# A change to a kernel

A Trainium2 kernel in Tile. Each change is traced through the code before it is run; then its result is given, and at the end why.

## The inputs

From the reference program:

~~~python
D_MODEL = 1024
BATCH = 1
SEQ = 1024
DEPTH = 1
DEC_BATCH = 1
DEC_SEQ = 64
PAST_LEN = 256
CHUNK = 64
Q_BLOCK = 128
HEAD_DIM = 64
FOX_HEADS = 4
DIFF_HEADS = 4
DIFF_DK = 32
DIFF_DV = 64
SB_HEADS = 4
GDN_HEADS = 4
GDN_DK = 64
GDN_DV = 64
CONV_WIDTH = 4
GDN_CHUNK = CHUNK
N_BRANCH = 4
BRANCH_W = 256
D_FF = -(-(8 * D_MODEL) // (3 * 256)) * 256
EPS = 1e-6
GDN_CONV_CH = GDN_HEADS * (2 * GDN_DK + GDN_DV)
FOX_COLS = 3 * FOX_HEADS * HEAD_DIM + FOX_HEADS
DIFF_COLS = 2 * DIFF_HEADS * 2 * DIFF_DK + DIFF_HEADS * DIFF_DV
SB_COLS = 3 * SB_HEADS * HEAD_DIM
GDN_COLS = GDN_CONV_CH + 2 * GDN_HEADS + GDN_HEADS * GDN_DV
GATE_COLS = N_BRANCH * D_MODEL
N_IN = FOX_COLS + DIFF_COLS + SB_COLS + GDN_COLS + GATE_COLS
SPLITS = (FOX_COLS, FOX_COLS + DIFF_COLS, FOX_COLS + DIFF_COLS + SB_COLS, FOX_COLS + DIFF_COLS + SB_COLS + GDN_COLS)
F32 = jnp.float32
kernel_name = 'hybrid_streaming_encoder_step'
_first_inputs = setup_inputs
_narrow_inputs = setup_inputs
~~~

The reference program's inputs, by name, type and shape:

~~~text
x_prompt: float32 [1, 1024, 1024]
x_sample: float32 [1, 64, 1024]
cache_fox_k: float32 [1, 1, 256, 4, 64]
cache_fox_v: float32 [1, 1, 256, 4, 64]
cache_fox_logf: float32 [1, 1, 256, 4]
cache_diff_k: float32 [1, 1, 256, 4, 64]
cache_diff_v: float32 [1, 1, 256, 4, 64]
cache_sb_k: float32 [1, 1, 256, 4, 64]
cache_sb_v: float32 [1, 1, 256, 4, 64]
state_gdn: float32 [1, 1, 4, 64, 64]
state_gdn_conv: float32 [1, 1, 3, 768]
norm1_g: float32 [1, 1024]
w_in: float32 [1, 1024, 7436]
b_fox_f: float32 [1, 4]
diff_lq1: float32 [1, 32]
diff_lk1: float32 [1, 32]
diff_lq2: float32 [1, 32]
diff_lk2: float32 [1, 32]
diff_subln_g: float32 [1, 64]
gdn_conv_w: float32 [1, 4, 768]
gdn_a_log: float32 [1, 4]
gdn_dt_bias: float32 [1, 4]
gdn_norm_g: float32 [1, 64]
w_branch: float32 [1, 4, 256, 1024]
w_out: float32 [1, 1024, 1024]
norm2_g: float32 [1, 1024]
w_ffn_gate: float32 [1, 1024, 2816]
w_ffn_up: float32 [1, 1024, 2816]
w_ffn_down: float32 [1, 2816, 1024]
final_norm_g: float32 [1024]
~~~

## The kernel

This version passes the check below. Parts that the changes do not touch are left out, as marked.

~~~python
import math
from contextlib import ExitStack
import concourse.bass as bass
import concourse.tile as tile
from concourse import mybir
from concourse.masks import make_identity
from concourse._compat import with_exitstack
F16 = mybir.dt.float16
BF16 = mybir.dt.bfloat16
F32 = mybir.dt.float32
AF = mybir.ActivationFunctionType
ALU = mybir.AluOpType
AX = mybir.AxisListType
PSUM = bass.MemoryType.PSUM
P = 128
D = 1024
KD = D // P
SEQ, SMP, PAST = 1024, 64, 256
T = SEQ + SMP
NT = 9
NH = 4
BW = 256
DFF = 2816
KF = DFF // P
EPS = 1e-6
OFF_FOX, OFF_DIFF, OFF_SB, OFF_GDN, OFF_GATE = 0, 772, 1540, 2308, 3340
OFF_ABZ = OFF_GDN + 768
PIECES = [(0, 364), (364, 364), (728, 360)]
WS = 32.0
IWS = 1.0 / WS
PS = 1024.0
IPS = 1.0 / PS
BIG = 1e30
LAM_INIT = 0.8 - 0.6 * math.exp(0.0)
HT = T // 2
GROUPS = (2, 4, 4, 4, 4, 4)
HSLOT = 6
PAIRED = (8, 0, 4, 1, 5, 2, 6, 3, 7)
QORD = (7, 6, 5, 4, 3, 2, 8, 1, 0)
FILL_SB, FILL_FOX, FILL_DIFF, FILL_GDN = 0.0143, 0.006, 0.0155, 8
def rows(t):
    return P if t < 8 else SMP
@with_exitstack
def tile_hybrid_encoder(ctx, tc, i, o):
    nc = tc.nc
    act, vec, gps, pe, sync = nc.scalar, nc.vector, nc.gpsimd, nc.tensor, nc.sync
    def acopy(out, in_, scale=1.0):
        return act.activation(out, in_, AF.Copy, scale=scale)
    def stt(out, in0, s, in1, op0, op1):
        return vec.scalar_tensor_tensor(out=out, in0=in0, scalar=s, in1=in1, op0=op0, op1=op1)
    def tt(out, in0, in1, op, eng=None):
        return (eng or vec).tensor_tensor(out=out, in0=in0, in1=in1, op=op)
    def ts(out, in0, s1, s2, op0, op1=None, eng=None):
        if op1 is None:
            return (eng or vec).tensor_scalar(out=out, in0=in0, scalar1=s1, scalar2=None, op0=op0)
        return (eng or vec).tensor_scalar(out=out, in0=in0, scalar1=s1, scalar2=s2, op0=op0, op1=op1)
    def bc(ap, shape):
        return ap.to_broadcast(shape)
    cp = ctx.enter_context(tc.tile_pool(name="const", bufs=1))
    gs_ = ExitStack()
    gs = gs_.enter_context(tc.tile_pool(name="gs", bufs=1, side="right"))
    up = ctx.enter_context(tc.tile_pool(name="u", bufs=1))
    wp = ctx.enter_context(tc.tile_pool(name="w", bufs=2, reuse_waits="tile"))
    pp_ = ExitStack()
    pp = pp_.enter_context(tc.tile_pool(name="ps", bufs=1, space=PSUM))
    def pd(name="pd"):
        return pp.tile([P, 512], F32, tag="d", name=name, bufs=2)
    def psc(name="psc"):
        return pp.tile([P, 512], F32, tag="s", name=name, bufs=3)
    def pso(name="pso"):
        return pp.tile([P, 512], F32, tag="o", name=name, bufs=1)
    def pgd(name="pgd"):
        return pp.tile([P, 512], F32, tag="g", name=name, bufs=2)
    ident = gs.tile([P, P], F32, name="ident")
    make_identity(nc, ident)
    identb = gs.tile([P, P], BF16, name="identb")
    vec.tensor_copy(identb, ident)
    mh = cp.tile([P, 1], F32, name="mh")
    vec.memset(mh, -0.5)
    mhb = gs.tile([P, 64], F32, name="mhb")
    vec.memset(mhb, -0.5)
    def afsel(t, cols, cm, base, op, fill):
        gps.affine_select(out=t, in_=t, compare_op=op, fill=fill, base=base, pattern=cols, channel_multiplier=cm)
    mk_fox = gs.tile([P, P], BF16, name="mk_fox")
    mk_sb = gs.tile([P, P], BF16, name="mk_sb")
    mk_diff = gs.tile([P, P], BF16, name="mk_diff")
# ... lines 87 to 91 left out
    vec.memset(mk_diff[0:64, 64:128], -BIG)
    def load_unit(parts, n, kk=8):
        with tc.high_priority():
            return load_unit_(parts, n, kk, wt("wh"), wt("wl"))
# ... lines 96 to 98 left out
    def wt(tag):
        pool = wp
        if w3:
            nwt[tag] = nwt.get(tag, 0) + 1
            if nwt[tag] % 3 == 0:
                pool = w3[0]
        return pool.tile([P, 8 * BW], F16, tag=tag, name=tag, bufs=2 if pool is wp else 1)
    def load_unit_(parts, n, kk, wh, wl, w32t=None):
        wh, wl = (a.rearrange("p (k c) -> p k c", k=8) for a in (wh, wl))
        for k0 in range(0, kk, 4):
            kn = min(4, kk - k0)
            w32 = w32t() if w32t else wp.tile([P, 4, BW], F32, tag="w32", name="w32", bufs=3)
# ... lines 111 to 121 left out
    def gemm_b(ps, n, xh, xl, tok, wu, N, ks=None):
        wh, wl = wu
        K = wh.shape[1] if ks is None else ks
        for k in range(K):
            a = xh[:, k, tok:tok + n]
            b = xl[:, k, tok:tok + n]
            pe.matmul(ps[:n, :N], lhsT=a, rhs=wh[:, k, :N], start=(k == 0), stop=False)
            pe.matmul(ps[:n, :N], lhsT=a, rhs=wl[:, k, :N], start=False, stop=False)
            pe.matmul(ps[:n, :N], lhsT=b, rhs=wh[:, k, :N], start=False, stop=(k == K - 1))
    def gemm_2(ps, n, xh, xl, tok, wa, wb, N):
        for k in range(KD):
            for x, q in ((xh, 0), (xh, 1), (xl, 0)):
                for h, w in enumerate((wa, wb)):
                    pe.matmul(ps[h * n:h * n + n, :N], lhsT=x[:, k, tok:tok + n], rhs=w[q][:, k, :N],
                              start=(k == 0 and x is xh and q == 0), stop=(k == KD - 1 and x is xl))
    def gemm_a(ps, wu, m0, xh, xl, off, n, K):
        wh, wl = wu
        for k in range(K):
            a = wh[:, k, m0:m0 + P]
            b = wl[:, k, m0:m0 + P]
            pe.matmul(ps[:, :n], lhsT=a, rhs=xh[:, k, off:off + n], start=(k == 0), stop=False)
            pe.matmul(ps[:, :n], lhsT=a, rhs=xl[:, k, off:off + n], start=False, stop=False)
            mm = pe.matmul(ps[:, :n], lhsT=b, rhs=xh[:, k, off:off + n], start=False, stop=(k == K - 1))
        return mm
    def rms_to(pool, xt, n, g_bc, outh, outl, tok):
        u32 = pool.tile([P, D], F32, tag="nu", name="u32", bufs=2)
        ss = pool.tile([P, 1], F32, tag="nss", name="ss", bufs=3)
        act.activation(u32[:n], xt[:n], AF.Square, accum_out=ss[:n])
        rs = pool.tile([P, 1], F32, tag="nrs", name="rs", bufs=3)
# ... lines 151 to 163 left out
    def xrows(t):
        return xp[t * P:(t + 1) * P] if t < 8 else xs
# ... lines 166 to 169 left out
    sp = sp_.enter_context(tc.tile_pool(name="sp", bufs=1, side="right", reuse_waits="tile"))
    pj = pj_.enter_context(tc.tile_pool(name="pj", bufs=1, side="right", reuse_waits="tile"))
    wa = wa_.enter_context(tc.tile_pool(name="wa", bufs=1, side="right", reuse_waits="tile"))
    u1 = up.tile([P, 2, KD, T], F16, tag="u", name="u1")
    uh, ul = u1[:, 0], u1[:, 1]
    with tc.tile_pool(name="n1", bufs=1, reuse_waits="tile") as n1:
        g1 = n1.tile([P, D], F32, name="g1")
        xts = []
        with tc.high_priority():
            for t in range(NT):
                xt = n1.tile([P, D], F32, tag="xt", name="xt", bufs=6)
                early = sync.dma_start(xt[:rows(t)], xrows(t))
                xts.append(xt)
                if t == 0:
                    sync.dma_start(g1, i["norm1_g"][0].partition_broadcast(P))
                    wua = load_unit_([(w_in, 0, OFF_ABZ, 264), (w_in, 0, OFF_FOX + 768, 4)], 268, 8,
                                     *(wa.tile([P, 8 * 268], F16, name="wa" + q) for q in "hl"),
                                     lambda: wa.tile([P, 4, 268], F32, tag="wa32", name="wa32", bufs=2))
# ... lines 188 to 192 left out
    KW = SEQ + PAST + SMP
    kd_ = {b: tc.dram_tile([KW, 1024 if b == "diff" else 512], F16, name="kd_" + b) for b in ("sb", "fox", "diff")}
    vd = {b: tc.dram_tile([KW, 512], F16, name="vd_" + b) for b in ("sb", "fox", "diff")}
    od = {b: tc.dram_tile([2, P, 2, T], F16, name="od_" + b) for b in ("sb", "fox")}
    gtd = {b: tc.dram_tile([D, T], F32, name="gtd_" + b) for b in ("sb", "fox", "diff", "gdn")}
    for b in ("diff", "gdn"):
        od[b] = tc.dram_tile([T, 512], F16, name="od_" + b)
    abf = gs.tile([P, NT, 12], F32, name="abf")
    vec.memset(abf, 0.0)
    gsm = gs.tile([P, 8], F32, name="gsm")
# ... lines 203 to 206 left out
    nega = gs.tile([P, 4], F32, name="nega")
    with tc.issue_after(early.ins):
        sync.dma_start(nega, i["gdn_a_log"][0].partition_broadcast(P))
    gnb = gs.tile([P, 64], F32, name="gnb")
# ... lines 211 to 213 left out
    wu = wua
    for t in range(NT):
        n = rows(t)
        ps = pd()
# ... lines 218 to 220 left out
        vec.tensor_scalar(out=abf[:n, t, 0:8], in0=ps[:n, 0:8], scalar1=IWS, scalar2=None, op0=ALU.mult)
        vec.tensor_scalar(out=abf[:n, t, 8:12], in0=ps[:n, 264:268], scalar1=IWS, scalar2=None, op0=ALU.mult)
        zt = pj.tile([P, BW], F32, tag="ev32", name="zt", bufs=4)
        acopy(zt[:n], ps[:n, 8:264], 0.5 * IWS)
        hp_.__exit__(None, None, None)
        zh = pj.tile([P, BW], F32, tag="ev32", name="zh", bufs=4)
# ... lines 227 to 232 left out
    fa = gs.tile([P, NT, 8], F32, name="fa")
    tt(fa[:, :, 0:4], abf[:, :, 8:12], bc(gsm[:, None, 0:4], [P, NT, 4]), ALU.add)
    tt(fa[:, :, 4:8], abf[:, :, 0:4], bc(gsm[:, None, 4:8], [P, NT, 4]), ALU.add)
    spl = gs.tile([P, NT, 8], F32, name="spl")
# ... lines 237 to 239 left out
    lf = gs.tile([P, NT + 2, 4], F32, name="lf")
    stt(lf[:, 0:NT], fa[:, :, 0:4], 0.0, spl[:, :, 0:4], ALU.min, ALU.subtract)
    gg = gs.tile([P, NT, 4], F32, name="gg")
# ... lines 243 to 245 left out
    beta = gs.tile([P, NT, 4], F32, name="beta")
# ... lines 247 to 254 left out
    cmp_ = cm_.enter_context(tc.tile_pool(name="cm", bufs=1, side="right", reuse_waits="tile"))
    cc_ = cmp_.tile([NH, 2, SEQ + PAST + SMP], F32, name="cc_")
    cT, cS = cc_[:, 0], cc_[:, 1]
    for t0, cols in (((0, 1, 2, 3), 0), ((4, 5, 6, 7), 512), ((9, 10, 8), 1024)):
        ps = psc("pct")
# ... lines 260 to 265 left out
    z4 = cmp_.tile([NH, SEQ], F32, name="z4")
    vec.memset(z4, 0.0)
    vec.tensor_tensor_scan(out=cS[:, 0:SEQ], data0=cT[:, 0:SEQ], data1=z4, initial=0.0, op0=ALU.add, op1=ALU.add)
    vec.tensor_tensor_scan(out=cS[:, SEQ:], data0=cT[:, SEQ:], data1=z4[:, 0:PAST + SMP], initial=0.0,
                           op0=ALU.add, op1=ALU.add)
# ... lines 271 to 275 left out
    def krow(t):
        return t * P if t < 8 else SEQ + PAST
    def put_k(b, src, s, n, row, r0=0):
        r = slice(r0, r0 + n)
        if b == "diff":
            ks = pj.tile([P, 8, 4, 32], F16, tag="ks", name="ks", bufs=4)
# ... lines 282 to 285 left out
        else:
            ks = pj.tile([P, NH, 2, 64], F16, tag="ks", name="ks", bufs=4)
# ... lines 288 to 291 left out
    def put_v(b, src, s, n, row, r0=0):
        r = slice(r0, r0 + n)
        vs = pj.tile([P, NH, 2, 64], F16, tag="vs", name="vs", bufs=4)
        s4 = src.rearrange("p (h e) -> p h e", h=NH)
        acopy(vs[r, :, 0, :], s4, s)
        stt(vs[r, :, 1, :], s4, s, vs[r, :, 0, :], ALU.mult, ALU.subtract)
        sync.dma_start(vd[b][row:row + n], vs[r].rearrange("p h l e -> p (h l e)"))
    def put_q(b, src, n, t):
        s = -IWS if b == "fox" else IWS
        if b == "diff":
            qs = pj.tile([P, 8, 2, 2, 32], F16, tag="qs", name="qs", bufs=5)
# ... lines 303 to 306 left out
        else:
            qs = pj.tile([P, NH, 2, 2, 64], F16, tag="qs", name="qs", bufs=5)
# ... lines 309 to 315 left out
    def proj_bank():
        nproj[0] += 1
        if not wide[0]:
            return pd()
        return (psc if nproj[0] % 2 else pd)()
    def project(b):
        off = br_off[b]
# ... lines 323 to 329 left out
        for which, name in zip((1, 2), br_out[b]):
            wu = load_unit([(w_in, 0, off + which * BW, BW)], BW)
            put = put_k if which == 1 else put_v
            for j in range(2):
                c32 = pj.tile([P, BW], F32, tag="ev32", name="c32", bufs=4)
                sync.dma_start(c32, i["cache_" + name][0, 0, j * P:(j + 1) * P].rearrange("p h e -> p (h e)"))
                put(b, c32, 1.0, P, SEQ + j * P)
            for t in (8, 0, 1, 2, 3, 4, 5, 6, 7):
# ... lines 338 to 346 left out
                with tc.high_priority():
                    if r0:
                        put_q(b, ps[:n, :BW], n, t)
                    e32 = pj.tile([P, BW], F32, tag="ev32", name="e32", bufs=4)
# ... lines 351 to 358 left out
    def qgeom(t):
        if t < 8:
            return P, 0, (t + 1) * P, [(j, P) for j in range(t + 1)]
        return SMP, SEQ, PAST + SMP, [(8, P), (9, P), (10, SMP)]
    def chunks(W):
        return [(c, min(512, W - c)) for c in range(0, W, 512)]
    def p_tiles(W, n):
        nb = (W + P - 1) // P
        st = at.tile([P, 2, 1024], F16, tag="st", name="st", bufs=3)
        sv = st.rearrange("p a b -> p (a b)")[:, :2 * nb * P].rearrange("p (a b) -> p a b", a=2)
        if W % P:
            vec.memset(sv[:n, :, W:], 0.0)
        pt = at.tile([P, 16, P], F16, tag="pt", name="pt", bufs=4)
        def transpose():
            sync.dma_start_transpose(out=pt[:, 0:2 * nb, 0:n], in_=sv[:n].rearrange("p a b -> p (a b)"))
            return lambda hl, j, ks: pt[:ks, hl * nb + j, 0:n]
        return sv, transpose
    def scores(ps, n, w, q0, q1, kk, col, mask, diag):
        two = q1 is not None
        last = mask is None and not two
        pe.matmul(ps[:n, :w], lhsT=q0, rhs=kk[:, col:col + w], start=True, stop=last)
        if mask is not None:
            pe.matmul(ps[:n, diag:diag + n], lhsT=identb[:n, :n], rhs=mask[:n, :n], start=False, stop=not two)
        if two:
            pe.matmul(ps[:n, :w], lhsT=q1, rhs=kk[:, col:col + w], start=False, stop=True)
    def pv_pair(b, pair, t, n, vt, vl, pts):
        ps = pso("pv")
        nb = len(vl)
        for j, (vi, ks) in enumerate(vl):
            for q, (vh, ph) in enumerate(((0, 0), (1, 0), (0, 1))):
                for hp in range(2):
                    pe.matmul(ps[64 * hp:64 * hp + 64, :n], lhsT=vt[:ks, vi, hp, vh, :],
                              rhs=pts[hp](ph, j, ks), start=(j == 0 and q == 0), stop=(j == nb - 1 and q == 2))
        os_ = at.tile([P, 2, P], F16, tag="os", name="os", bufs=2)
        acopy(os_[:, 0, :n], ps[:, :n], IPS)
        stt(os_[:, 1, :n], ps[:, :n], IPS, os_[:, 0, :n], ALU.mult, ALU.subtract)
        gps.dma_start(od[b][pair, :, :, t * P:t * P + n], os_[:, :, :n])
    def load_kv(b, pair):
        nk = 4 if b == "diff" else 2
        kT = []
        for q in range(0, nk, 2):
            k2 = at.tile([P, 2, KW], F16, tag="k", name="kT", bufs=3)
            sync.dma_start_transpose(out=k2, in_=kd_[b][:, (pair * nk + q) * P:(pair * nk + q + 2) * P])
            kT += [k2[:, 0], k2[:, 1]]
        vt = at.tile([P, 11, 2, 2, 64], F16, tag="v", name="vt", bufs=2)
# ... lines 404 to 408 left out
    def load_q(b, pair, t, n):
        qt = at.tile([P, 4, P], F16, tag="qt", name="qt", bufs=3)
        sync.dma_start_transpose(out=qt[:, :, 0:n], in_=qd[b][t * P:t * P + n, pair * 512:(pair + 1) * 512])
        return qt
    dense, side = [], []
    debt = [0.0]
    def drain(gens, last=None):
        while gens if last is None else last in gens:
            for _ in gens[0]:
                pass
            gens.pop(0)
    def fill(us):
        debt[0] += us
        debt[0] = min(debt[0], us + 4.0)
        while dense and debt[0] > 0:
            c = next(dense[0], None)
            if c is None:
                dense.pop(0)
            else:
                debt[0] -= c
        if side and next(side[0], None) is None:
            side.pop(0)
    def attend_sb():
        for pair in range(2):
            kT, vt = load_kv("sb", pair)
            for t in QORD:
# ... lines 435 to 437 left out
                for hp in range(2):
                    z = at.tile([P, 1024], F32, tag="wk", name="z", bufs=6)
                    e = at.tile([P, 1024], F32, tag="wk", name="e", bufs=6)
                    cu = at.tile([P, 1024], F32, tag="wk", name="cu", bufs=6)
# ... lines 442 to 462 left out
    def attend_fox():
        for pair in range(2):
            kT, vt = load_kv("fox", pair)
            ckb = cb.tile([P, 2, KW], F32, tag="ckb", name="ckb", bufs=1)
            for hp in range(2):
                gps.dma_start(ckb[:, hp], ckd[2 * pair + hp].partition_broadcast(P))
            for t in QORD:
                n, kc, W, vl = qgeom(t)
                qt = load_q("fox", pair, t, n)
                pts = []
                for hp in range(2):
                    s = at.tile([P, 1024], F32, tag="wk", name="s", bufs=6)
                    mn = at.tile([P, 4], F32, tag="sm", name="mn", bufs=6)
                    for c, (c0, w) in enumerate(chunks(W)):
                        ps = psc()
                        diag = W - n - c0 if c0 + w == W else None
                        scores(ps, n, w, qt[:, 2 * hp, :n], qt[:, 2 * hp + 1, :n], kT[hp], kc + c0,
                               mk_fox if diag is not None else None, diag)
                        vec.tensor_tensor_reduce(
                            out=s[:n, c0:c0 + w], in0=ps[:n, :w], in1=ckb[:n, hp, kc + c0:kc + c0 + w], scale=0.125,
                            scalar=(3e38 if c == 0 else mn[:n, c - 1:c]), op0=ALU.add, op1=ALU.min,
                            accum_out=mn[:n, c:c + 1])
                    act.activation(s[:n, :W], s[:n, :W], AF.Exp, scale=-1.0, bias=mn[:n, c:c + 1], accum_out=mn[:n, 2:3])
                    vec.reciprocal(mn[:n, 3:4], mn[:n, 2:3])
                    ts(mn[:n, 3:4], mn[:n, 3:4], PS, None, ALU.mult)
                    sv, tr = p_tiles(W, n)
                    acopy(sv[:n, 0, :W], s[:n, :W], mn[:n, 3:4])
                    stt(sv[:n, 1, :W], s[:n, :W], mn[:n, 3:4], sv[:n, 0, :W], ALU.mult, ALU.subtract)
                    pts.append(tr())
                fill(FILL_FOX * W)
                pv_pair("fox", pair, t, n, vt, vl, pts)
    lq = gs.tile([P, 4, 32], F32, name="lq")
# ... lines 495 to 498 left out
    lam = gs.tile([P, 2], F32, name="lam")
    vec.tensor_reduce(out=lam, in_=lq[:, 0:2], op=ALU.add, axis=AX.X)
    act.activation(lam, lam, AF.Exp)
    nlam = gs.tile([P, 1], F32, name="nlam")
    stt(nlam, lam[:, 1:2], -LAM_INIT, lam[:, 0:1], ALU.add, ALU.subtract)
    gsub = gs.tile([P, 64], F32, name="gsub")
# ... lines 505 to 507 left out
    SC = 32.0 ** -0.5
    def diff_out(pair, t, n, nb, vl, vt, hp, pt, o32):
# ... lines 510 to 515 left out
        t32 = at.tile([P, 64], F32, tag="t64", name="t32", bufs=2)
# ... lines 517 to 520 left out
        sq = at.tile([P, 2, 64], F32, tag="o32", name="sq", bufs=3)
        act.activation(sq[:n], o32[:n], AF.Square)
        ss = at.tile([P, 4], F32, tag="sm", name="ssd", bufs=6)
        vec.tensor_reduce(out=ss[:n, 0:2], in_=sq[:n], op=ALU.add, axis=AX.X)
# ... lines 525 to 528 left out
        os_ = at.tile([P, 2, 2, 64], F16, tag="osd", name="osd", bufs=2)
# ... lines 530 to 533 left out
    def attend_diff():
        for pair in range(2):
            kT, vt = load_kv("diff", pair)
            for t in QORD:
                n, kc, W, vl = qgeom(t)
                nb = len(vl)
                o32 = at.tile([P, 2, 64], F32, tag="o32", name="o32", bufs=3)
                qt = load_q("diff", pair, t, n)
                for hp in range(2):
                    sm = at.tile([P, 16], F32, tag="sm16", name="sm16", bufs=4)
                    pr = []
                    ch = chunks(W)
                    for c in range(2):
                        p = at.tile([P, 1024], F32, tag="wk", name="p", bufs=6)
                        pss = []
                        for cc, (c0, w) in enumerate(ch):
                            ps = psc()
                            m = mk_diff if (t < 8 and c0 + w == W) else None
                            scores(ps, n, w, qt[:, 2 * hp + c, :n], None, kT[2 * hp + c], kc + c0, m, W - n - c0)
                            vec.tensor_reduce(out=sm[:n, 2 * c + cc:2 * c + cc + 1], in_=ps[:n, :w], op=ALU.max, axis=AX.X)
                            pss.append(ps)
                        nm = sm[:n, 4 + c:5 + c]
                        if len(ch) == 2:
                            tt(nm, sm[:n, 2 * c:2 * c + 1], sm[:n, 2 * c + 1:2 * c + 2], ALU.max)
                            ts(nm, nm, -SC, None, ALU.mult)
                        else:
                            ts(nm, sm[:n, 2 * c:2 * c + 1], -SC, None, ALU.mult)
                        for cc, (c0, w) in enumerate(ch):
                            act.activation(p[:n, c0:c0 + w], pss[cc][:n, :w], AF.Exp, scale=SC, bias=nm,
                                           accum_out=sm[:n, 6 + 2 * c + cc:7 + 2 * c + cc])
                        if len(ch) == 2:
# ... lines 565 to 582 left out
    XG = 3 + SEQ + 3 + SMP
    def gdn_project(xg):
        for u2 in range(3):
            wu = load_unit([(w_in, 0, OFF_GDN + u2 * BW, BW)], BW)
            for m in range(2):
                for off, n in PIECES:
                    ps = pd()
                    gemm_a(ps, wu, m * P, uh, ul, off, n, KD)
                    np_ = min(n, SEQ - off)
                    with tc.high_priority():
                        acopy(xg[:, 2 * u2 + m, 3 + off:3 + off + np_], ps[:, :np_], IWS)
                        if np_ < n:
                            acopy(xg[:, 2 * u2 + m, XG - SMP:], ps[:, np_:n], IWS)
# ... lines 596 to 601 left out
    eg = gs.tile([P, 2, 36], F32, name="eg")
    last_tanh = [None]
    def gdn_pass1(g1p, xg):
        ubd = g1p.tile([P, P], F32, name="ubd")
# ... lines 606 to 608 left out
        half = g1p.tile([P, 2, P], F32, name="half")
# ... lines 610 to 613 left out
        ps = pgd("pgc")
# ... lines 615 to 617 left out
        gc = g1p.tile([P, 3, 36], F32, name="gc")
        vec.tensor_copy(gc.rearrange("p a b -> p (a b)"), ps[:, 0:108])
        act.activation(eg, gc[:, 1:3], AF.Exp)
        egc = g1p.tile([P, 36], F32, name="egc")
        act.activation(egc, gc[:, 0], AF.Exp)
        ekd = g1p.tile([P, 36], F32, name="ekd")
# ... lines 624 to 627 left out
        fac = g1p.tile([P, NT, 6, NH], F32, name="fac")
# ... lines 629 to 637 left out
        gcs = g1p.tile([36, P], F32, name="gcs")
# ... lines 639 to 641 left out
        dT = g1p.tile([P, 36, 64], F32, name="dT")
        for c in range(2):
            sync.dma_start(dT[64 * c:64 * c + 64], gcd[:, c].partition_broadcast(64))
        mge = g1p.tile([P, 64], F32, name="mge")
# ... lines 646 to 648 left out
        wc = g1p.tile([P, 6, 4], F32, name="wc")
# ... lines 650 to 653 left out
        def scores_of(t, n, gt, rec2):
# ... lines 655 to 663 left out
            a32 = g1p.tile([P, NH, 64], F32, tag="a32", name="a32", bufs=1)
            n32 = g1p.tile([P, NH, 64], F32, tag="n32", name="n32", bufs=2)
# ... lines 666 to 674 left out
        for grp in range(2):
            lo = 512 * grp
            width = 512 if grp == 0 else 512 + 3 + SMP
            sT = g1p.tile([P, 6, 579], F32, tag="sT", name="sT", bufs=1)
            for j in range(6):
# ... lines 680 to 687 left out
                th = g1p.tile([P, 579], F32, tag="th", name="th", bufs=1)
# ... lines 689 to 696 left out
            for t in (range(0, 4) if grp == 0 else range(4, 9)):
# ... lines 698 to 703 left out
                nat = g1p.tile([P, 8, 64], F32, tag="nat", name="nat", bufs=2)
                acopy(nat[:n].rearrange("p a e -> p (a e)"), pa[:n])
                sq = g1p.tile([P, 8, 64], F32, tag="sqg", name="sqg", bufs=1)
                act.activation(sq[:n].rearrange("p a e -> p (a e)"), pa[:n], AF.Square)
                rr = g1p.tile([P, 8], F32, tag="rr", name="rr", bufs=2)
# ... lines 709 to 711 left out
                ff = g1p.tile([P, 6, NH], F32, tag="ff", name="ff", bufs=2)
                tt(ff[:n, 0:2], fac[:n, t, 0:2], bc(rr[:n, None, 0:4], [n, 2, NH]), ALU.mult, eng=gps)
                tt(ff[:n, 2:6], fac[:n, t, 2:6], bc(rr[:n, None, 4:8], [n, 4, NH]), ALU.mult, eng=gps)
                tv = g1p.tile([P, 6, NH, 64], F32, tag="tv", name="tv", bufs=1)
# ... lines 716 to 718 left out
                stg = g1p.tile([P, 5, NH, 2, 64], F16, tag="stg", name="stg", bufs=1)
# ... lines 720 to 726 left out
                gt = g1p.tile([P, 4, NH, P], F16, tag="gt", name="gt", bufs=2)
                sync.dma_start_transpose(out=gt.rearrange("p v h t -> p (v h) t")[:, :, 0:n],
                                         in_=stg[:n, 1:5].rearrange("p v h l e -> p (v h l e)"))
                rec1 = g1p.tile([P, 1536], F16, tag="rec1", name="rec1", bufs=1)
                rec2 = g1p.tile([P, 1536], F16, tag="rec2", name="rec2", bufs=2)
# ... lines 732 to 736 left out
                vb = g1p.tile([P, NH, 64], F32, tag="vb", name="vb", bufs=1)
# ... lines 738 to 748 left out
    def gdn_solve():
        NP = 17 * NH
        with tc.tile_pool(name="gp2", bufs=1, side="right", reuse_waits="tile") as g2p:
            X = g2p.tile([NP, 2, 32, 32], F32, name="X")
            tmp = g2p.tile([NP, 512], F32, name="tmpx")
# ... lines 754 to 772 left out
    def new_state(S32, Sh, Sl):
        acopy(Sh, S32, 16.0)
        stt(Sl, S32, 16.0, Sh, ALU.mult, ALU.subtract)
    def gdn_seq(g3):
        ttbd = []
        for q in range(2):
            a = g3.tile([P, 2, NH, P], F16, name=f"ttbd{q}")
# ... lines 780 to 782 left out
        for q in range(2):
            a = g3.tile([P, NH, 64], F32, name=f"tt32{q}")
# ... lines 785 to 788 left out
        for q in range(2):
            a = g3.tile([P, 2, NH, 64], F16, name=f"vh{q}")
            vec.memset(a, 0.0)
            vhs.append(a)
        def fresh_state():
            return (g3.tile([P, NH, 64], F16, tag="Sh", name="Sh", bufs=2),
                    g3.tile([P, NH, 64], F16, tag="Sl", name="Sl", bufs=2))
        S32p = g3.tile([P, NH, 64], F32, name="S32p")
        S32s = g3.tile([P, NH, 64], F32, name="S32s")
# ... lines 798 to 800 left out
        for t in [8] + list(range(8)):
# ... lines 802 to 808 left out
            t11 = g3.tile([P, NH, 32], F32, tag="t11", name="t11", bufs=2)
            y21 = g3.tile([P, NH, 32], F32, tag="y21", name="y21", bufs=2)
# ... lines 811 to 833 left out
            rec1 = g3.tile([P, 1536], F16, tag="rec1", name="rec1b", bufs=1)
            rec2 = g3.tile([P, 1536], F16, tag="rec2", name="rec2b", bufs=2)
# ... lines 836 to 839 left out
            qe = g3.tile([P, NH, P], F16, tag="qe", name="qe", bufs=2)
# ... lines 841 to 853 left out
            u0 = g3.tile([P, NH, 64], F32, tag="u0", name="u0", bufs=2)
            acopy(u0[:n].rearrange("p h e -> p (h e)"), pu[:n, 0:256], 16.0)
            kc = g3.tile([P, NH, P], F16, tag="kc", name="kc", bufs=2)
# ... lines 857 to 859 left out
            zt = g3.tile([P, BW], F32, tag="zt", name="ztg", bufs=2)
# ... lines 861 to 863 left out
            for c in range(nch):
# ... lines 865 to 870 left out
                S1 = g3.tile([P, NH, 64], F32, tag="S1", name="S1", bufs=2)
                tt(S1, S32, bc(e4[:, :, None], [P, NH, 64]), ALU.mult)
                vn = g3.tile([P, NH, 64], F32, tag="vn", name="vn", bufs=2)
# ... lines 874 to 898 left out
            sq = g3.tile([P, NH, 64], F32, tag="sqo", name="sqo", bufs=1)
            pov = po[:n, 0:256].rearrange("p (h e) -> p h e", h=NH)
            act.activation(sq[:n], pov, AF.Square)
            ss = g3.tile([P, NH], F32, tag="sso", name="sso", bufs=2)
            vec.tensor_reduce(out=ss[:n], in_=sq[:n], op=ALU.add, axis=AX.X)
            ts(ss[:n], ss[:n], 2.0 ** -18 / 64, EPS, ALU.mult, ALU.add, eng=gps)
            tt(ss[:n], ss[:n], mhb[:n, 0:NH], ALU.pow, eng=gps)
            tt(z4g[:n], z4g[:n], bc(ss[:n, :, None], [n, NH, 64]), ALU.mult)
            tt(z4g[:n], z4g[:n], pov, ALU.mult)
            os_ = g3.tile([P, 2, BW], F16, tag="osg", name="osg", bufs=2)
            acopy(os_[:n, 0], zt[:n])
            tt(os_[:n, 1], zt[:n], os_[:n, 0], ALU.subtract)
            gps.dma_start(od["gdn"][t * P:t * P + n], os_[:n].rearrange("p l c -> p (l c)"))
    bidx = {"fox": 0, "diff": 1, "sb": 2, "gdn": 3}
    def spill_gates(b, sp):
        j = bidx[b]
        for d2 in range(4):
            wu = load_unit([(w_in, 0, OFF_GATE + j * D + d2 * BW, BW)], BW)
            for m in range(2):
                d = 2 * d2 + m
                for off, n in PIECES:
                    pg = pd("pgs")
                    gemm_a(pg, wu, m * P, uh, ul, off, n, KD)
                    th = sp.tile([P, 364], F32, tag="ths", name="ths", bufs=2)
                    with tc.high_priority():
                        acopy(th[:, :n], pg[:, :n], 0.5 * IWS)
                    gps.dma_start(gtd[b][d * P:(d + 1) * P, off:off + n], th[:, :n])
                    yield 3.7
    with tc.tile_pool(name="gp1", bufs=1, side="right", reuse_waits="tile") as g1p:
        xg = g1p.tile([P, 6, XG], F32, name="xg")
        vec.memset(xg[:, :, 0:3], 0.0)
        with tc.issue_after(early.ins):
            for j in range(6):
                sync.dma_start(xg[:, j, 3 + SEQ:6 + SEQ], i["state_gdn_conv"][0, 0][:, j * P:(j + 1) * P].rearrange("w p -> p w"))
# ... lines 933 to 941 left out
    at = ap_.enter_context(tc.tile_pool(name="at", bufs=1, reuse_waits="tile"))
# ... lines 943 to 945 left out
    with tc.issue_after(pre.ins):
        side.append(gdn_solve())
        attend_sb()
    drain(dense)
    drain(side)
    pj_.close()
    cb_ = ExitStack()
    cb = cb_.enter_context(tc.tile_pool(name="cb", bufs=1, side="right", reuse_waits="tile"))
    gd_ = ExitStack()
    g3 = gd_.enter_context(tc.tile_pool(name="gp3", bufs=1, side="right", reuse_waits="tile"))
    dense += [spill_gates(b, sp) for b in gtd]
    side.append(gdn_seq(g3))
    attend_fox()
    drain(side)
    gd_.close()
    cb_.close()
    br_ = ExitStack()
    brp = br_.enter_context(tc.tile_pool(name="br", bufs=1, side="right", reuse_waits="tile"))
    attend_diff()
    drain(dense)
    ap_.close()
    gp_ = ExitStack()
    mT = up.tile([P, 2, KD, T], F16, tag="u", name="mT")
    w3p = ctx.enter_context(tc.tile_pool(name="w3", bufs=1, reuse_waits="tile"))
    w3.append(w3p)
    w_out = i["w_out"][0]
    wus = []
    def load_out(c):
        if len(wus) < 3:
            slots = [wt("wh"), wt("wl")]
        else:
            slots = [w3p.tile([P, 8 * BW], F16, name="wo" + q) for q in "hl"]
        wus.append((c, load_unit_([(w_out, 0, c * BW, BW)], BW, 8, *slots)))
    gt_pool = gp_.enter_context(tc.tile_pool(name="gates", bufs=1, reuse_waits="tile"))
    wbr = i["w_branch"][0]
    pbk = (psc, pgd, psc, pgd, psc)
    nb_ = [0]
    mg = [(brp if d < 3 else gt_pool).tile([P, T], F32, tag=f"mg{d}", name=f"mg{d}") for d in range(KD)]
    order = ("sb", "fox", "diff", "gdn")
    for bi, b in enumerate(order):
        j = bidx[b]
        oT = brp.tile([P, 2, 2, T], F16, tag="oT", name="oT", bufs=2)
        if b in ("sb", "fox"):
            for pr in range(2):
                gps.dma_start(oT[:, :, pr], od[b][pr])
        else:
            sync.dma_start_transpose(out=oT.rearrange("p l r t -> p (l r) t"), in_=od[b])
        wbh = brp.tile([P, 2, D], F16, tag="wbh", name="wbh", bufs=2)
        wbl = brp.tile([P, 2, D], F16, tag="wbl", name="wbl", bufs=2)
        for k in range(2):
            w32 = wp.tile([P, 4, BW], F32, tag="w32", name="wb32", bufs=3)
            wv = w32.rearrange("p a b -> p (a b)")[:, :D]
            sync.dma_start(wv, wbr[j, k * P:(k + 1) * P])
            acopy(wbh[:, k], wv, WS)
            stt(wbl[:, k], wv, WS, wbh[:, k], ALU.mult, ALU.subtract)
        last = bi == len(order) - 1
        for c in {1: (1, 2), 2: (3, 0)}.get(bi, ()):
            load_out(c)
        for d, (off, n) in [(d, PIECES[p]) for p in (0, 2, 1) for d in range(KD)] if last else \
                [(d, p) for d in range(KD) for p in PIECES]:
            th = (brp if bi == 0 else gt_pool).tile([P, 364], F32, tag=("th0" if bi == 0 else "th"), name="thg",
                                                    bufs=(4 if bi == 0 else 12))
            sync.dma_start(th[:, :n], gtd[b][d * P:(d + 1) * P, off:off + n])
            act.activation(th[:, :n], th[:, :n], AF.Tanh)
            pt = pbk[nb_[0] % len(pbk)]("ptb")
            nb_[0] += 1
            last_ptb = gemm_a(pt, (wbh, wbl), d * P, oT[:, 0], oT[:, 1], off, n, 2)
            if bi == 0:
                stt(mg[d][:, off:off + n], th[:, :n], 1.0, pt[:, :n], ALU.add, ALU.mult)
            else:
                stt(th[:, :n], th[:, :n], 1.0, pt[:, :n], ALU.add, ALU.mult)
                tt(mg[d][:, off:off + n], mg[d][:, off:off + n], th[:, :n], ALU.add,
                   eng=vec if (d % 3 == 2 if last else off >= 728) else gps)
            if last:
                sl = slice(off, off + n)
                acopy(mT[:, 0, d, sl], mg[d][:, sl], 0.5 * IWS)
                stt(mT[:, 1, d, sl], mg[d][:, sl], 0.5 * IWS, mT[:, 0, d, sl], ALU.mult, ALU.subtract)
    gp_.close()
    br_.close()
    sp_.close()
    gs_.close()
    xp_ = ctx.enter_context(tc.tile_pool(name="X", bufs=1, reuse_waits="tile"))
    X = xp_.tile([P, 2, 28, HT], F16, name="X")
    op_ = ExitStack()
    opool = op_.enter_context(tc.tile_pool(name="op", bufs=1, reuse_waits="tile"))
    x2p = ctx.enter_context(tc.tile_pool(name="x2", bufs=1, side="right", reuse_waits="tile"))
    Sp = ctx.enter_context(tc.tile_pool(name="S", bufs=1, side="right", reuse_waits="tile"))
    x2a = x2p.tile([P, NT, D], F32, name="x2a")
    x2 = [x2a[:, t] for t in range(NT)]
    g2 = opool.tile([P, D], F32, tag="g2", name="g2")
# ... lines 1036 to 1039 left out
    HK = D // 2
    def norm_into(xt, n, u32, junk):
        ss = opool.tile([P, 1], F32, tag="nss", name="ss", bufs=3)
        act.activation(junk[:n], xt[:n], AF.Square, accum_out=ss[:n])
        rs = opool.tile([P, 1], F32, tag="nrs", name="rs", bufs=3)
        ts(rs[:n], ss[:n], 1.0 / D, EPS, ALU.mult, ALU.add, eng=gps)
        tt(rs[:n], rs[:n], mh[:n], ALU.pow, eng=gps)
        stt(u32[:n], xt[:n], rs[:n], g2[:n], ALU.mult, ALU.mult)
    xlo = [None]
    def norm_pair(xa, xb, n, col, last=False):
        ua = opool.tile([P, 2, HK], F32, tag="nu", name="ua", bufs=2)
        ub = opool.tile([P, 2, HK], F32, tag="nu", name="ub", bufs=2)
        T3_ = opool.tile([P, 3, HK], F32, tag="nT", name="nT", bufs=1)
# ... lines 1053 to 1063 left out
        for src, b0, nb in ((ua, 0, 2), (ub, 2, 2), (T3_, 4, 3)):
            if last and b0 == 2:
                yield
            sh = opool.tile([P, 3, HK], F16, tag="nst", name="nsh", bufs=4)
            sl = opool.tile([P, 3, HK], F16, tag="nst", name="nsl", bufs=4)
            acopy(sh[:n, :nb], src[:n])
            xlo[0] = tt(sl[:n, :nb], src[:n], sh[:n, :nb], ALU.subtract)
            for hl, st in ((0, sh), (1, sl)):
                sync.dma_start_transpose(out=X[:, hl, 4 * b0:4 * (b0 + nb), col:col + n],
                                         in_=st[:n, :nb].rearrange("p a b -> p (a b)"))
    pob = (pd, pgd, pd, pgd)
    def out_tile(t, c, wu):
        n = rows(t)
        ps = pob[nb_[0] % len(pob)]("pout")
        nb_[0] += 1
        with tc.issue_after(last_ptb.ins):
            gemm_b(ps, n, mT[:, 0], mT[:, 1], t * P, wu, BW)
        cs = slice(c * BW, (c + 1) * BW)
        stt(x2[t][:n, cs], ps[:n, :BW], IWS, x2[t][:n, cs], ALU.mult, ALU.add)
    def out_pair(t):
        if 4 <= t < 8:
            return norm_pair(x2[t - 4], x2[t], P, (t - 4) * P, t == PAIRED[-1])
        return norm_pair(x2[8], None, 32, 4 * P) if t == 8 else iter(())
    def out_sample():
        for (ca, wa_), (cb2, wb_) in (wus[0:2], wus[2:4]):
            ps = pob[nb_[0] % len(pob)]("pout")
            nb_[0] += 1
            with tc.issue_after(last_ptb.ins):
                gemm_2(ps, SMP, mT[:, 0], mT[:, 1], 8 * P, wa_, wb_, BW)
            for r, c in ((slice(0, SMP), ca), (slice(SMP, P), cb2)):
                cs = slice(c * BW, (c + 1) * BW)
                stt(x2[8][r, cs], ps[r, :BW], IWS, x2[8][r, cs], ALU.mult, ALU.add)
        up_ = opool.tile([P, 2, HK], F32, tag="nu", name="xup", bufs=2).rearrange("p a b -> p (a b)")
# ... lines 1097 to 1109 left out
    HS = 0.125
    FPC = ((0, 256, ((0, 256),)), (256, 288, ((0, 256), (256, 32))))
    with tc.tile_pool(name="ps2", bufs=1, space=PSUM) as pf:
        hbig = up.tile([P, HSLOT, 2, T], F16, tag="u", name="hT")
        def bank(tag):
            return pf.tile([P, 512], F32, tag=tag, name="p" + tag, bufs=2)
        def w32t(k, c):
            a = wp.tile([P, 4, BW], F32, tag="w32", name="w32f", bufs=3)
            return a.rearrange("p a b -> p (a b)")[:, :k * c].rearrange("p (k c) -> p k c", k=k)
        def ffn_weights(f):
            with tc.high_priority():
# ... lines 1121 to 1124 left out
                if f == 1:
                    wait_x = tc.issue_after(xlo[0].ins)
                    wait_x.__enter__()
                S = Sp.tile([P, 2, 4, P], F32, tag="S", name="S", bufs=1)
# ... lines 1129 to 1131 left out
                def split(h, l, src):
                    acopy(h, src, WS)
                    stt(l, src, WS, h, ALU.mult, ALU.subtract)
# ... lines 1135 to 1148 left out
        XB = {"B11": 0, "B21": 1, "T3": 2, "B22": 3, "T1": 4, "T2": 5, "T4": 6}
        def prod(ps, w, xb, c0, n, start, after=None):
            wh, wl = w
            b0 = 4 * XB[xb]
            with tc.issue_after(after) if after is not None else ExitStack():
                for k in range(4):
                    xh_, xl_ = X[:, 0, b0 + k, c0:c0 + n], X[:, 1, b0 + k, c0:c0 + n]
                    pe.matmul(ps[:, :n], lhsT=wh[:, k], rhs=xh_, start=(start and k == 0), stop=False, skip_group_check=not start)
                    pe.matmul(ps[:, :n], lhsT=wh[:, k], rhs=xl_, start=False, stop=False, skip_group_check=not start)
                    mm = pe.matmul(ps[:, :n], lhsT=wl[:, k], rhs=xh_, start=False, stop=(k == 3), skip_group_check=not start)
            return mm
        ft = None
        def ffn_block(f, piece_major=False):
# ... lines 1162 to 1165 left out
            def tmp(tag):
                if ft is not None:
                    return ft.tile([P, 288], F32, tag=tag, name=tag, bufs=2)
                if tag == "p1":
                    t0.append(opool.tile([P, 3, 256], F32, tag="nst", name="t0", bufs=4))
                return t0[0][:, ("p1", "U2", "p5").index(tag)]
            def tmp2(tag):
                if ft is not None:
                    return ft.tile([P, 2, 288], F32, tag=tag, name=tag, bufs=2)
                if tag == "s2":
                    t0.append(opool.tile([P, 2, 2, 256], F32, tag="g2", name="t2", bufs=1))
                return t0[1][:, ("s2", "c2").index(tag)]
# ... lines 1178 to 1228 left out
            if piece_major:
# ... lines 1230 to 1236 left out
                ft = ctx.enter_context(tc.tile_pool(name="ft", bufs=1, side="right", reuse_waits="tile"))
# ... lines 1238 to 1244 left out
        def down(f0, hts):
            K = len(hts)
# ... lines 1247 to 1267 left out
        fp = ctx.enter_context(tc.tile_pool(name="ff", bufs=1, reuse_waits="tile"))
        acc = {}
        gf = fp.tile([P, D], F32, name="gf")
# ... lines 1271 to 1281 left out
        xo = fp.tile([SMP, D], F32, name="xo")
        sync.dma_start(xo, x2[8][SMP:])
        tt(x2[8][:SMP], x2[8][:SMP], xo, ALU.add)
        for t in (8, 0, 1, 2, 3, 4, 5, 6, 7):
            n = rows(t)
            ss = fp.tile([P, 2], F32, tag="fss", name="fss", bufs=4)
            xh = [x2[t][:n, c * HK:(c + 1) * HK] for c in range(2)]
            dst = o["y_prompt"][0, t * P:(t + 1) * P] if t < 8 else o["y_sample"][0]
            for c in range(2):
                sq = fp.tile([P, HK], BF16, tag="fsq", name="fsq", bufs=2)
# ... lines 1292 to 1302 left out
_INS = ["x_prompt", "x_sample", "cache_fox_k", "cache_fox_v", "cache_fox_logf", "cache_diff_k", "cache_diff_v",
# ... lines 1304 to 1306 left out
def _state(pre, n):
    kv = (1, 1, n, 4, 64)
    return [(pre + "fox_k", kv), (pre + "fox_v", kv), (pre + "fox_logf", (1, 1, n, 4)), (pre + "diff_k", kv),
            (pre + "diff_v", kv), (pre + "sb_k", kv), (pre + "sb_v", kv), (pre + "gdn_state", (1, 1, 4, 64, 64)),
            (pre + "gdn_conv", (1, 1, 3, 768))]
_OUTS = [("y_prompt", (1, 1024, 1024)), ("y_sample", (1, 64, 1024))] + _state("p_", 1024) + _state("s_", 64)
def kernel(**inputs):
# ... lines 1314 to 1319 left out
    arrays, ins, outs = {}, {}, {}
    for name in _INS:
        a = _np.ascontiguousarray(inputs[name])
        arrays[f"in_{name}_dram"] = a
        ins[name] = nc.dram_tensor(f"in_{name}_dram", a.shape, _mybir.dt.from_np(a.dtype), kind="ExternalInput").ap()
    for name, shape in _OUTS:
        outs[name] = nc.dram_tensor(f"out_{name}_dram", shape, _mybir.dt.float32, kind="ExternalOutput").ap()
# ... lines 1327 to 1331 left out
~~~

## The check

Each version is built for the chip and then run in the instruction-level simulator with its race detector on. The run must end, and the outputs must be finite and agree with the reference within bounds. A version can fail by a data race, a semaphore race, a deadlock, NaN or inf, wrong values, a read of memory that it has not written, or a refusal by the build. The simulator fills memory that was never written with NaN and refuses most reads of bytes that still belong to an earlier tile. Tile gives a tile its slot at its first write; tiles of one tag take their slots in the order in which the code first writes them, while other ready work may be reordered; a deadlock over slots is found when the kernel is built. The race detector takes semaphore waits and drains, with what follows from them, as order. Queue order serves between TensorE's matmuls and transposes, except in the row-tile case below; on another engine it does not order a compute instruction's write after an earlier compute instruction's read, whatever the distance. It also counts as data races, when nothing orders them, two engines on one PSUM bank and 32-partition quadrant, reads included; two matmuls from different row tiles of one tiling mode into one bank and quadrant; and two Pool instructions in which different Q7 cores both read or both write the same 16 partitions, the cores being counted from each operand's start partition. A wait on an engine's compute instruction covers its earlier compute instructions. Most reads of SBUF or PSUM bytes last written under another tensor's name are refused, padding included.

## Change 1, to the kernel above

~~~diff
--- before.py
+++ after.py
@@ -376,11 +376,12 @@
     def scores(ps, n, w, q0, q1, kk, col, mask, diag):
         two = q1 is not None
         last = mask is None and not two
-        pe.matmul(ps[:n, :w], lhsT=q0, rhs=kk[:, col:col + w], start=True, stop=last)
+        mm = pe.matmul(ps[:n, :w], lhsT=q0, rhs=kk[:, col:col + w], start=True, stop=last)
         if mask is not None:
             pe.matmul(ps[:n, diag:diag + n], lhsT=identb[:n, :n], rhs=mask[:n, :n], start=False, stop=not two)
         if two:
             pe.matmul(ps[:n, :w], lhsT=q1, rhs=kk[:, col:col + w], start=False, stop=True)
+        return mm
     def pv_pair(b, pair, t, n, vt, vl, pts):
         ps = pso("pv")
         nb = len(vl)
@@ -549,7 +550,9 @@
                         for cc, (c0, w) in enumerate(ch):
                             ps = psc()
                             m = mk_diff if (t < 8 and c0 + w == W) else None
-                            scores(ps, n, w, qt[:, 2 * hp + c, :n], None, kT[2 * hp + c], kc + c0, m, W - n - c0)
+                            mm = scores(ps, n, w, qt[:, 2 * hp + c, :n], None, kT[2 * hp + c], kc + c0, m, W - n - c0)
+                            if pair == 1 and t == 3:
+                                gate_mark[0] = mm
                             vec.tensor_reduce(out=sm[:n, 2 * c + cc:2 * c + cc + 1], in_=ps[:n, :w], op=ALU.max, axis=AX.X)
                             pss.append(ps)
                         nm = sm[:n, 4 + c:5 + c]
@@ -910,6 +913,7 @@
             tt(os_[:n, 1], zt[:n], os_[:n, 0], ALU.subtract)
             gps.dma_start(od["gdn"][t * P:t * P + n], os_[:n].rearrange("p l c -> p (l c)"))
     bidx = {"fox": 0, "diff": 1, "sb": 2, "gdn": 3}
+    gate_mark = [None]
     def spill_gates(b, sp):
         j = bidx[b]
         for d2 in range(4):
@@ -918,7 +922,8 @@
                 d = 2 * d2 + m
                 for off, n in PIECES:
                     pg = pd("pgs")
-                    gemm_a(pg, wu, m * P, uh, ul, off, n, KD)
+                    with tc.issue_after(gate_mark[0].ins) if b == "gdn" else ExitStack():
+                        gemm_a(pg, wu, m * P, uh, ul, off, n, KD)
                     th = sp.tile([P, 364], F32, tag="ths", name="ths", bufs=2)
                     with tc.high_priority():
                         acopy(th[:, :n], pg[:, :n], 0.5 * IWS)
@@ -953,7 +958,7 @@
     cb = cb_.enter_context(tc.tile_pool(name="cb", bufs=1, side="right", reuse_waits="tile"))
     gd_ = ExitStack()
     g3 = gd_.enter_context(tc.tile_pool(name="gp3", bufs=1, side="right", reuse_waits="tile"))
-    dense += [spill_gates(b, sp) for b in gtd]
+    dense += [spill_gates(b, sp) for b in ("sb", "fox", "diff")]
     side.append(gdn_seq(g3))
     attend_fox()
     drain(side)
@@ -965,7 +970,6 @@
     drain(dense)
     ap_.close()
     gp_ = ExitStack()
-    mT = up.tile([P, 2, KD, T], F16, tag="u", name="mT")
     w3p = ctx.enter_context(tc.tile_pool(name="w3", bufs=1, reuse_waits="tile"))
     w3.append(w3p)
     w_out = i["w_out"][0]
@@ -982,8 +986,14 @@
     nb_ = [0]
     mg = [(brp if d < 3 else gt_pool).tile([P, T], F32, tag=f"mg{d}", name=f"mg{d}") for d in range(KD)]
     order = ("sb", "fox", "diff", "gdn")
+    late = spill_gates("gdn", sp)
+    ptb = []
     for bi, b in enumerate(order):
         j = bidx[b]
+        if bi == len(order) - 1:
+            for _ in late:
+                pass
+            mT = up.tile([P, 2, KD, T], F16, tag="u", name="mT")
         oT = brp.tile([P, 2, 2, T], F16, tag="oT", name="oT", bufs=2)
         if b in ("sb", "fox"):
             for pr in range(2):
@@ -999,7 +1009,7 @@
             acopy(wbh[:, k], wv, WS)
             stt(wbl[:, k], wv, WS, wbh[:, k], ALU.mult, ALU.subtract)
         last = bi == len(order) - 1
-        for c in {1: (1, 2), 2: (3, 0)}.get(bi, ()):
+        for c in {2: (1, 2), 3: (3, 0)}.get(bi, ()):
             load_out(c)
         for d, (off, n) in [(d, PIECES[p]) for p in (0, 2, 1) for d in range(KD)] if last else \
                 [(d, p) for d in range(KD) for p in PIECES]:
@@ -1009,13 +1019,15 @@
             act.activation(th[:, :n], th[:, :n], AF.Tanh)
             pt = pbk[nb_[0] % len(pbk)]("ptb")
             nb_[0] += 1
-            last_ptb = gemm_a(pt, (wbh, wbl), d * P, oT[:, 0], oT[:, 1], off, n, 2)
+            ptb.append(gemm_a(pt, (wbh, wbl), d * P, oT[:, 0], oT[:, 1], off, n, 2))
+            if len(ptb) % 2 == 0 and not last:
+                next(late, None)
             if bi == 0:
                 stt(mg[d][:, off:off + n], th[:, :n], 1.0, pt[:, :n], ALU.add, ALU.mult)
             else:
                 stt(th[:, :n], th[:, :n], 1.0, pt[:, :n], ALU.add, ALU.mult)
                 tt(mg[d][:, off:off + n], mg[d][:, off:off + n], th[:, :n], ALU.add,
-                   eng=vec if (d % 3 == 2 if last else off >= 728) else gps)
+                   eng=gps if last and d % 3 != 2 else vec)
             if last:
                 sl = slice(off, off + n)
                 acopy(mT[:, 0, d, sl], mg[d][:, sl], 0.5 * IWS)
@@ -1076,7 +1088,7 @@
         n = rows(t)
         ps = pob[nb_[0] % len(pob)]("pout")
         nb_[0] += 1
-        with tc.issue_after(last_ptb.ins):
+        with tc.issue_after(ptb[-1].ins):
             gemm_b(ps, n, mT[:, 0], mT[:, 1], t * P, wu, BW)
         cs = slice(c * BW, (c + 1) * BW)
         stt(x2[t][:n, cs], ps[:n, :BW], IWS, x2[t][:n, cs], ALU.mult, ALU.add)
@@ -1088,7 +1100,7 @@
         for (ca, wa_), (cb2, wb_) in (wus[0:2], wus[2:4]):
             ps = pob[nb_[0] % len(pob)]("pout")
             nb_[0] += 1
-            with tc.issue_after(last_ptb.ins):
+            with tc.issue_after(ptb[-1].ins):
                 gemm_2(ps, SMP, mT[:, 0], mT[:, 1], 8 * P, wa_, wb_, BW)
             for r, c in ((slice(0, SMP), ca), (slice(SMP, P), cb2)):
                 cs = slice(c * BW, (c + 1) * BW)
~~~

### Trace

1. The diff, hunk by hunk.
 - `scores` keeps and returns its first matmul `mm` (a bank of tag "s").
 - `attend_diff` stores that `mm` in `gate_mark[0]` for `pair == 1 and t == 3`.
 - `gate_mark = [None]` is new, next to `bidx`.
 - `spill_gates` puts `gemm_a` under `tc.issue_after(gate_mark[0].ins)` when `b == "gdn"` (banks of tag "d").
 - `dense` gets three generators, not four.
 - `mT` (pool `up`, tag "u", bufs 1) moves from before the merge to its last branch.
 - `late = spill_gates("gdn", sp)` and `ptb = []` are new; `late` is exhausted at `bi == 3`.
 - `load_out` moves from branches 1 and 2 to 2 and 3 (tags "wh", "wl").
 - One `late` step is taken per two merge groups outside the last branch.
 - The merge add changes engine for branches 1 and 2.
 - `last_ptb` becomes `ptb[-1]` in `out_tile` and `out_sample`.

2. `gate_mark`. Is it None when read? A generator body does not run at creation. The three generators in `dense` have b in ("sb", "fox", "diff"), and the conditional expression evaluates `gate_mark[0].ins` only for "gdn". The first `next(late, None)` is in the merge, after `attend_diff()`. `QORD` contains 3, and at t = 3 `chunks(512)` gives one chunk, so hp 0,1 times c 0,1 set it four times; the last one stays. `gate_mark` is bound in the enclosing function before any call of `attend_diff`, and item assignment needs no nonlocal. `pe.matmul` results already serve as `.ins` through `gemm_a`, whose `mm` is returned. Closed.

3. The added edge. `issue_after` draws an edge from each traced TensorE instruction to one on TensorE that is earlier in the code. It points backwards, so it forms no cycle by itself. A gate matmul may be placed between the first matmul of that `scores` call and its mask matmul. Would that clear the open group's bits? The Trainium skill's PSUM page says `first_mm` clears only the bank holding its output; "pgs" is tag "d", the scores are tag "s", and two live tiles do not share a bank. Closed.

4. How far `late` runs. It yields 4 x 2 x 3 = 24 times, with a `load_unit` before yields 1, 7, 13 and 19. Each merge branch has 8 x 3 = 24 groups. Steps come at `len(ptb)` = 2, 4, ..., so step 1 is at group 2, step 12 at group 24 (end of bi 0), and step 24 at group 48, the last of bi 1. Step 25, at group 50 in bi 2, ends the generator; later calls return None. The loop at `bi == 3` finds it empty.

5. Weight slots. `wus` keeps three units until the output projection, and tags "wh"/"wl" have two slots in `wp` and one in `w3p`. Is a gate unit asked for while all three are held? `nwt` starts counting after `w3.append(w3p)`. Late loads are 1 (wp), 2 (wp), 3 (w3), 4 (wp). At bi 2 `load_out(1)` is 5 (wp) and `load_out(2)` is 6 (w3); at bi 3 `load_out(3)` is 7 (wp), and `load_out(0)` takes the separate "woh"/"wol" tiles because `len(wus) < 3` is false. Load 4 waits for a user of 1 or 2, 5 for the next, 6 for the users of 3, 7 for 4. All those users are in the code before bi 2 starts, since all 24 pieces were emitted by group 48. Units 5, 6, 7 then sit in three different slots. No gate load comes after them. Closed against a slot deadlock.

6. After the merge `nwt` is 7, where it was 3. If the next users come through `wt`, they get wp (8), w3 (9), wp (10), matching the kinds of slot held by 5, 6, 7, so the sequence stays a rotation. The body of `ffn_weights` is partly left out; nothing printed depends on the absolute count. The order of `wus` is still 1, 2, 3, 0, so `wus[0:2], wus[2:4]` in `out_sample` keep their pairs.

7. "w32", 3 slots, is shared by `wb32` and the late loads. Both are transient: DMA in, `acopy` and `stt` out. The `wbh`/`wbl` slots (bufs 2) that `wb32` at bi 3 feeds wait for bi 1's groups, which are earlier in the code. Late loads are under `high_priority`, but first writes of a tag keep code order. No cycle.

8. `mT` and `u1` share the one slot of tag "u". Do gate matmuls read `uh`/`ul` after `mT` claims it? The last `gemm_a(pg, wu, m * P, uh, ul, ...)` is emitted at group 48; the new `up.tile` call is at bi 3. The first write of `mT` is `acopy(mT[:, 0, d, sl], ...)` in bi 3, and it takes the slot only after u1's accessors, the late gates included. `out_tile` and `out_sample` run after the name is bound. Had `tile()` stayed above the loop, the first write would be at the same place. Closed.

9. PSUM. The pool has 2 + 3 + 1 + 2 = 8 banks. The merge rotates over `psc` and `pgd`, late gates over `pd`, so no new bank is needed. Each "pgs" bank is drained by `acopy(th[:, :n], pg[:, :n], 0.5 * IWS)` on ScalarE before its next writer; Tile orders the bank between engines. `nb_` is untouched by `late`, so it is still 96 at the output projection.

10. `ths` in `sp`: 2 slots, already there. `sp_.close()` is after the loop. `gps.dma_start(gtd[b]..., th)` still reads a slot late, and `x2a` may be placed over that space; tile releases depend on all accessors, this DMA included, so its first writer waits for the DMA's completion.

11. `gtd["gdn"]` is a DRAM tile now written from the GpSimd queue and read on sync within one phase. The Trainium skill's DMA page says one DMA that reads another's bytes must wait for its completion semaphore. Writes cover rows `d * P` for d 0..7 and columns 0-363, 364-727, 728-1087; the bi 3 reads `gtd[b][d * P:(d + 1) * P, off:off + n]` name the same rectangles under the same name and follow all 24 writes in the code. Tile tracks the read after write on this DRAM tile. Each value still holds 0.5 * IWS times the gate matmul's result in `pg`, and Tanh is applied on reading. Closed for race, for unwritten bytes and for values.

12. The add. The new `eng=gps if last and d % 3 != 2 else vec` gives the last branch the same choice as before. In bi 1 and 2 it is VectorE for every piece: fp32, SBUF, 128 partitions, both inputs starting at partition 0, legal. `stt` writes `th`, the next VectorE instruction reads it; the skill's VectorE page warns that queue order does not make this safe, and Tile inserts that dependency's semaphore. VectorE in bi 2 to GpSimd in bi 3 on `mg[d]` is a tracked cross-engine dependency. Pool instructions on `mg` all start at partition 0, so a core meets only its own 16 partitions.

13. Space: no new on-chip tile or tag; `mT` is the same size in the same slot, and `w3p` holds the same tags. `drain(dense)` and `fill` accept an empty list.

14. Weighing. No fault came out of the printed lines. The riskiest new access is the late gates' read of `uh`/`ul` together with their claims on "wh"/"wl" near the units that `wus` holds; `{2: (1, 2), 3: (3, 0)}` with 24 steps finished at group 48, and `mT = up.tile(...)` inside `bi == len(order) - 1`, close it. The remaining risk lies in left-out lines. The forecast is a pass.

Verdict before the run: it passes the check (chance of passing: 88 in 100).

### Result

The version passed the check. It also gave the right result on a Trainium2 chip.

## Why change 1 passed

A near version deadlocked:

~~~text
DeadlockException: Deadlock detected!
Tile wh_14714 (needed by I-14718, InstActivation from kernel.py::48) is waiting for a slot of tag 'wh' (without tag= or offset=, a tile's tag is its name) of pool 'w' (bufs=2); all of that tag's slots are held by wh_14159, wh_14169.
Tile w32f_16218 (needed by I-16220, InstDMACopy from kernel.py::1136) is waiting for a slot of tag 'w32' of pool 'w' (bufs=3); all of that tag's slots are held by w32_14716, w32_14720, w32f_16217.
If the tiles on a line above must be live at the same time, raise bufs= for their tag or give some of them another tag.
  line 1339, in kernel: with _tile.TileContext(nc, schedule_with_timeline_sim=True) as tc:
~~~

From that version to this one:

~~~diff
--- before.py
+++ after.py
@@ -1021,5 +1021,5 @@
             nb_[0] += 1
             ptb.append(gemm_a(pt, (wbh, wbl), d * P, oT[:, 0], oT[:, 1], off, n, 2))
-            if len(ptb) % 3 == 0 and not last:
+            if len(ptb) % 2 == 0 and not last:
                 next(late, None)
             if bi == 0:
@@ -1089,5 +1089,5 @@
         ps = pob[nb_[0] % len(pob)]("pout")
         nb_[0] += 1
-        with tc.issue_after(ptb[-9 if t == 0 else -1].ins):
+        with tc.issue_after(ptb[-1].ins):
             gemm_b(ps, n, mT[:, 0], mT[:, 1], t * P, wu, BW)
         cs = slice(c * BW, (c + 1) * BW)
@@ -1101,5 +1101,5 @@
             ps = pob[nb_[0] % len(pob)]("pout")
             nb_[0] += 1
-            with tc.issue_after(ptb[-9].ins):
+            with tc.issue_after(ptb[-1].ins):
                 gemm_2(ps, SMP, mT[:, 0], mT[:, 1], 8 * P, wa_, wb_, BW)
             for r, c in ((slice(0, SMP), ca), (slice(SMP, P), cb2)):
~~~

The easiest place to break was the two-slot tags "wh"/"wl" of pool `w`, where gate units and output units take turns. `wt` sends each third request to `w3`.

With `if len(ptb) % 2 == 0 and not last:` the 24 gate pieces end at group 48, before branch 2. The four gate loads are requests 1, 2 (pool `w`), 3 (`w3`) and 4 (`w`). `load_out` for chunks 1, 2, 3 makes requests 5 (`w`), 6 (`w3`) and 7 (`w`). Request 7 waits only for request 4's gate matmuls, which are earlier.

With `% 3` only 16 pieces are done after branch 1, so three gate units are loaded. `load_out` for chunks 1 and 2 is then requests 4 and 5, both in pool `w`. The fourth gate unit, before piece 19 at group 57, is request 6 in `w3`. Chunk 3 is request 7, again in `w`, whose two slots hold units that only the later output projection releases. The message names `wh_14714` waiting on `wh_14159` and `wh_14169`; likely these are chunk 3, and chunks 1 and 2. The blocked load keeps `w32_14716` and `w32_14720`, hence likely the "w32" line.

The rotation comes from the code, the slot shortage from the message.

The trace in hindsight. The forecast was right. Steps 4 and 5 decided it: 12 pieces per branch, all 24 by group 48, and requests 5, 6, 7 in three different slots. The near run confirms that this count is what matters. Step 6 reasons about left-out lines of `ffn_weights`, and says so; the pass settles that the later requests find slots in the build. The pass also confirms step 7 on "w32" and, for the simulator, steps 9 to 12; the chip run gave the right result.

To carry over. When loads are interleaved with others that share a rotating set of slots, number every request in code order and check that no long-held units fill a pool from which another unit is requested before their last use. Redo the count when the interleaving rate changes.
